# Layer with gated linear attention, convolution branch and product-key memory lookup

A Trainium2 kernel in raw Bass, and a series of changes to it. Each change is traced through the code, then its result is given.

The sync engine streams weight slabs into the slots of `raw`; the scalar engine and the vector engine split each tile into `w_hi` and `w_lo`, and the tensor engine multiplies both with the activations into PSUM banks. The pool sets up constants, counted to 15 in `consts`, and later gathers rows of `pk_u` and `pk_v` into `u_ring` (8 slots) and `v_ring` (4 slots). In the memory part an item is one token block and one head: the scalar engine copies its `scores` into `stage`, `search` on the vector engine finds 16 indices, `dot` uses the gathered `u` rows, and `sum_v` on the tensor engine adds the `v` rows weighted by `diag`. The five instruction streams are ordered by semaphores alone, with counts computed from the item, tile or block number, which may be a loop variable.

## The inputs

The reference program's inputs, by name, type and shape:

~~~text
x: float32 [1, 512, 1024]
p: float32 [1, 1, 512, 256]
w_in: float32 [1, 1024, 9216]
lb_param: float32 [2, 1024]
hg_norm_g: float32 [1, 1024]
conv_w: float32 [1, 3, 1024]
conv_b: float32 [1, 1024]
w_branch_a: float32 [1, 1024, 1024]
w_branch_b: float32 [1, 1024, 1024]
w_out: float32 [1, 1024, 1024]
ln1_g: float32 [1, 1024]
ln1_b: float32 [1, 1024]
pk_w_q: float32 [1, 1024, 2048]
pk_sub_keys: float32 [1, 8, 2, 128, 128]
pk_u: float32 [1, 16384, 1024]
pk_v: float32 [1, 16384, 1024]
ln2_g: float32 [1, 1024]
ln2_b: float32 [1, 1024]
ple_w_gate: float32 [1, 1024, 1024]
ple_w_proj: float32 [1, 256, 1024]
~~~

## The kernel

This version passes the check below. Parts that the changes do not touch are left out, as marked.

~~~python
from contextlib import ExitStack
import concourse.bass as bass
import numpy as np
from concourse import mybir
P = 128
F32 = mybir.dt.float32
F32R = mybir.dt.float32r
U32 = mybir.dt.uint32
ALU = mybir.AluOpType
ACT = mybir.ActivationFunctionType
AX_X = mybir.AxisListType.X
def build(nc, x, p, w_in, lb_param, hg_norm_g, conv_w, conv_b, w_branch_a, w_branch_b, w_out,
          ln1_g, ln1_b, pk_w_q, pk_sub_keys, pk_u, pk_v, ln2_g, ln2_b, ple_w_gate, ple_w_proj, out):
    SEQ, D = x.shape[1], x.shape[2]
    TB = SEQ // P
    KT = D // P
    HEADS = lb_param.shape[1] // P
    CH = 64
    NCH = SEQ // CH
    PKH = pk_sub_keys.shape[1]
    NK = pk_sub_keys.shape[3]
    TOPK = 16
    ALPHA = 2.0 ** 0.25
    LN_EPS, RMS_EPS = 1e-5, 1e-6
    CW = 2 * P
    PLE = p.shape[3]
    UR, VR, DR = 8, 4, 4
    ITEMS = TB * PKH
    PIECES = [(0, 1), (1, TB)]
# ... lines 30 to 32 left out
    with ctx:
        K = 1024
        at = nc.sbuf_base + (-nc.sbuf_base) % 64
        def place(name, shape, dt, offset):
            return nc.alloc_sbuf_tensor_at(name, [P] + shape, dt, offset=offset)
# ... lines 38 to 54 left out
        def scratch(name, shape, offset, dt=F32):
            return place(name, shape, dt, offset)
# ... lines 57 to 88 left out
        def small(name, shape, dt=F32):
            t = place(name, shape, dt, misc[0])
            misc[0] += -(-int(np.prod(shape)) * 4 // 32) * 32
            return t
        ident = small("ident", [P])
        NV = 2 * HEADS + HEADS + 3 * KT + KT
# ... lines 95 to 102 left out
        u_ring = place("u_ring", [UR, D], F32, o_ring)
        v_ring = place("v_ring", [VR, D], F32, o_ring + UR * 4 * K)
        qhT = [place("qhT0", [2, SEQ - P], F32, o_ring + UR * 4 * K),
               place("qhT1", [2, SEQ - P], F32, o_mix + 16 * K)]
        ln1 = place("ln1", [2, D], F32, o_ln)
# ... lines 108 to 116 left out
        cand = small("cand", [TOPK * TOPK])
        hot = small("hot", [TOPK * TOPK])
        best = small("best", [2, TOPK])
        best_i = small("best_i", [2, TOPK], U32)
        top = small("top", [TOPK])
        pos = small("pos", [TOPK], U32)
        pos_hi, pos_lo = small("pos_hi", [TOPK], U32), small("pos_lo", [TOPK], U32)
        sel = small("sel", [2, TOPK])
        idx = small("idx", [2, TOPK], U32)
        idx_v = small("idx_v", [2, TOPK], U32)
        top_e = small("top_e", [TOPK])
        e_sum, e_rec = small("e_sum", [1]), small("e_rec", [1])
        weight = small("weight", [2, TOPK])
        dots = small("dots", [2, TOPK])
        gelu = small("gelu", [TOPK])
        coef = small("coef", [TOPK])
        iota16 = small("iota16", [TOPK])
        diag = small("diag", [DR, P])
        stats = small("stats", [2, 6])
# ... lines 136 to 139 left out
        psum = ctx.enter_context(nc.psum_tensor("psum", [P, 8, 512], F32))
        B = [psum[:, i, :] for i in range(8)]
        x_cur = psum[:, 2:4, :].rearrange("p a d -> p (a d)")
        def sem(name):
            return ctx.enter_context(nc.semaphore(name))
        x_in = [sem(f"x_in{b}") for b in range(TB)]
        vecs_in = sem("vecs_in")
        raw_in = [sem(f"raw_in{i}") for i in range(4)]
        consts = sem("consts")
        vec_t = sem("vec_t")
        lb_step = sem("lb_step")
# ... lines 151 to 169 left out
        x1_cur = sem("x1_cur")
        u_in = [sem(f"u_in{i}") for i in range(UR)]
        v_in = [sem(f"v_in{i}") for i in range(VR)]
        u_used, v_used, diag_done = sem("u_used"), sem("v_used"), sem("diag_done")
        staged, tk, exp_done, idx_done, idxv_done = sem("staged"), sem("tk"), sem("exp_done"), sem("idx_done"), sem("idxv_done")
        rec_done, weight_done, gelu_done, coef_done = sem("rec_done"), sem("weight_done"), sem("gelu_done"), sem("coef_done")
        acc_out = sem("acc_out")
        fin_in, p_in = sem("fin_in"), sem("p_in")
        x2_step, x2_var, x2_rstd, x2_done = sem("x2_step"), sem("x2_var"), sem("x2_rstd"), sem("x2_done")
        x2_tr, x2T_done, p_tr, pT_done = sem("x2_tr"), sem("x2T_done"), sem("p_tr"), sem("pT_done")
        g_mm, g_sig, p_mm, fin_step, x3_done = sem("g_mm"), sem("g_sig"), sem("p_mm"), sem("fin_step"), sem("x3_done")
        block = ctx.enter_context(nc.Block())
        TK, TK_DIFF = 25, 17
        JOB_AT = [4, 10, 14]
        CONSTS = 15
        wait_regs = {}
        def wait_apart(eng, semaphore, value):
            if not isinstance(value, int):
                if eng not in wait_regs:
                    wait_regs[eng] = eng.alloc_register("wait_value")
                eng.reg_mov(wait_regs[eng], value)
                value = wait_regs[eng]
                eng.wait_ge(consts, CONSTS)
            eng.wait_ge(semaphore, value)
        Q, FZ, IV, OG, CB, CC, CHH, GA, GB = [i * D for i in range(9)]
        A_SECT = [FZ, Q, IV, OG]
        C_SECT = [CHH, CC, CB]
        G_SECT = [GA, GB]
        A_UNITS = 4 * HEADS
        C_UNITS = 3 * KT
        G_SLOT = [3, 0]
        def unit_a(h, j):
            return 4 * h + j
        def unit_c(c, j):
            return A_UNITS + 3 * c + j
        def unit_g(c, j):
            return A_UNITS + C_UNITS + 2 * c + j
        T_CHUNKS = 4 + 4 + 4 + PKH
        RAW_LOADS = [3 * (KT // 2), 2 * (KT // 2), 2 * (KT // 2)]
        def t_chunk(pc, m):
            n = T_CHUNKS * pc + m
            slot = (n + 1) % 3
            return n, slot, RAW_LOADS[slot] + n // 3 + 1
        def blocks(pc):
            return range(*PIECES[pc])
        def t_base(pc):
            return sum(16 + 6 * len(blocks(q)) + 4 * PKH for q in range(pc))
        def use_merge(pc, c, i):
            return t_base(pc) + 4 * c + i
        def use_out(pc, c, b):
            return t_base(pc) + 16 + len(blocks(pc)) * c + b - blocks(pc)[0]
        def use_turn(pc, b, kh):
            return t_base(pc) + 16 + 4 * len(blocks(pc)) + 2 * (b - blocks(pc)[0]) + kh
        def use_query(pc, h, i):
            return t_base(pc) + 16 + 6 * len(blocks(pc)) + 4 * h + i
        def chunk_end(n):
            pc, m = divmod(n, T_CHUNKS)
            if m < 8:
                return use_merge(pc, m // 2, 2 * (m % 2) + 1) + 1
            if m < 12:
                return use_out(pc, m - 8, blocks(pc)[-1]) + 1
            return use_query(pc, m - 12, 1) + 1
        def t_reader(r):
            pc = 0 if r < t_base(1) else 1
            n_dve, n_act = 16 + 4 * len(blocks(pc)), 2 * len(blocks(pc)) + 4 * PKH
            before_dve = sum(16 + 4 * len(blocks(q)) for q in range(pc))
            before_act = sum(2 * len(blocks(q)) + 4 * PKH for q in range(pc))
            i = r - t_base(pc)
            return (t_dve, before_dve + i + 1) if i < n_dve else (t_act, before_act + i - n_dve + 1)
        @block.sync
        def _(sp):
# ... lines 241 to 246 left out
                           (conv_b.rearrange("a (c k) -> (a c) k", k=P), KT)):
                sp.dma_start(vec_rows[rows:rows + n, :], src).then_inc(vecs_in, 16)
                rows += n
            def load(slot, col):
                sp.dma_start(raw[:, slot], w_in_v[:, :, bass.ds(col, CW)]).then_inc(raw_in[slot], 16)
            for j in range(4):
                load(j, A_SECT[j])
            with sp.Fori(1, HEADS // 2) as hp:
                for j in range(4):
                    wait_apart(sp, lo_done, 8 * hp - 8 + 5 + j)
                    load(j, A_SECT[j] + hp * CW)
            for j in range(3):
                sp.wait_ge(lo_done, unit_a(HEADS - 1, j) + 1)
                load(j, C_SECT[j])
            sp.wait_ge(lo_done, unit_a(HEADS - 1, 3) + 1)
            load(G_SLOT[0], GA)
            with sp.Fori(1, KT // 2) as cp:
                for j in range(3):
                    wait_apart(sp, lo_done, 6 * cp - 6 + A_UNITS + 3 + j + 1)
                    load(j, C_SECT[j] + cp * CW)
            sp.wait_ge(lo_done, unit_c(KT - 1, 0) + 1)
            load(G_SLOT[1], GB)
            with sp.Fori(1, KT // 2) as cp:
                for j in range(2):
                    wait_apart(sp, lo_done, 4 * cp - 4 + A_UNITS + C_UNITS + 2 + j + 1)
                    load(G_SLOT[j], G_SECT[j] + cp * CW)
            def tail_load(pc, m, w, col):
                n, slot, _ = t_chunk(pc, m)
                if n < 3:
                    sp.wait_ge(lo_done, (unit_g(KT - 1, 1), unit_c(KT - 1, 1), unit_c(KT - 1, 2))[slot] + 1)
                else:
                    sp.wait_ge(t_done, chunk_end(n - 3))
                sp.dma_start(raw[:, slot], w.rearrange("(k p) n -> p k n", p=P)[:, :, col:col + CW]).then_inc(
                    raw_in[slot], 16)
            def tail_loads(pc):
                for c in range(4):
                    tail_load(pc, 2 * c, w_branch_a[0], c * CW)
                    tail_load(pc, 2 * c + 1, w_branch_b[0], c * CW)
                    if pc == 0 and c == 0:
                        sp.wait_ge(oT_done, HEADS)
                        for i, g in enumerate((ln1_g, ln1_b)):
                            sp.dma_start(ln1[:, i, :], g[0].partition_broadcast(P)).then_inc(ln1_in, 16)
                        sp.wait_ge(lo_done, unit_g(KT - 1, 0) + 1)
                        sp.dma_start(keysT[:], pk_sub_keys[0].rearrange("h s k d -> k (h s) d")).then_inc(keys_in, 16)
                for c in range(4):
# ... lines 292 to 295 left out
            tail_loads(1)
            sp.wait_ge(t_done, use_query(1, 0, 0))
            sp.dma_start(w_gate[:], ple_w_gate[0].rearrange("(k p) n -> p k n", p=P)).then_inc(fin_in, 16)
            sp.wait_ge(t_done, t_base(2))
            sp.wait_ge(*t_reader(t_base(2) - 1))
            sp.dma_start(w_ple[:], ple_w_proj[0].rearrange("(k p) n -> p k n", p=P)).then_inc(fin_in, 16)
            for i, g in enumerate((ln2_g, ln2_b)):
# ... lines 303 to 305 left out
            def store(b):
                sp.wait_ge(x3_done, b + 1)
                sp.dma_start(ov[:, bass.ds(b, 1), :].rearrange("p a d -> p (a d)"), x2[:]).then_inc(stored, 16)
            def load_p(b):
                sp.dma_start(p_sb[:], pv[:, bass.ds(b, 1), :].rearrange("p a d -> p (a d)")).then_inc(p_in, 16)
            load_p(0)
            with sp.Fori(0, TB - 1) as b:
# ... lines 313 to 317 left out
        def _(pool):
            pool.memset(ident[:], 0.0).then_inc(consts, 1)
            pool.memset(causal[:], 1.0).then_inc(consts, 1)
            pool.memset(ones[:], 1.0 / P).then_inc(consts, 1)
            pool.memset(chunk_mask[:], 1.0).then_inc(consts, 1)
            pool.memset(u_pad[:, 0:2], 0.0).then_inc(consts, 1)
            pool.memset(k_even[:], 0.0).then_inc(consts, 1)
            pool.memset(k_odd[:], 0.0).then_inc(consts, 1)
            pool.memset(att[:], 0.0).then_inc(consts, 1)
            pool.memset(eps_rms[:], RMS_EPS).then_inc(consts, 1)
            pool.memset(eps_ln[:], LN_EPS).then_inc(consts, 1)
            pool.wait_ge(consts, 10)
            pool.affine_select(out=ident[:], in_=ident[:], compare_op=ALU.not_equal, fill=1.0, base=0,
                               pattern=[[-1, P]], channel_multiplier=1).then_inc(consts, 1)
            pool.affine_select(out=causal[:], in_=causal[:], compare_op=ALU.is_ge, fill=0.0, base=0,
                               pattern=[[1, P]], channel_multiplier=-1).then_inc(consts, 1)
            pool.memset(chunk_mask[:].rearrange("p (c t) -> p c t", t=CH)[:, :, 0:1], 0.0).then_inc(consts, 1)
            pool.wait_ge(consts, 13)
            pool.memset(causal[0:CH, CH:P], 0.0).then_inc(consts, 1)
            pool.iota(iota16[:], [[1, TOPK]], base=0, channel_multiplier=0,
                      allow_small_or_imprecise_dtypes=True).then_inc(consts, 1)
            u_rows, v_rows = pk_u[0], pk_v[0]
            def gather_u(i, s, j):
                if not (isinstance(i, int) and 16 * i + j < UR):
                    wait_apart(pool, u_used, TOPK * i + j - UR + 1)
                pool.indirect_dma_start(u_ring[:, j % UR, :], None, u_rows,
                                        bass.IndirectOffsetOnAxis(idx[:, s, j:j + 1], 0)).then_inc(u_in[j % UR], 16)
            def gather_v(g, s, j):
                if not (isinstance(g, int) and 16 * g + j < VR):
                    wait_apart(pool, v_used, TOPK * g + j - VR + 1)
                pool.indirect_dma_start(v_ring[:, j % VR, :], None, v_rows,
                                        bass.IndirectOffsetOnAxis(idx_v[:, s, j:j + 1], 0)).then_inc(v_in[j % VR], 16)
            def keep_idx(g, s):
                pool.tensor_copy(idx_v[:, s, :], idx[:, s, :]).then_inc(idxv_done, 1)
                wait_apart(pool, idxv_done, g + 1)
            def item(i, s):
                first = isinstance(i, int) and i == 0
                wait_apart(pool, idx_done, i + 1)
                if not first:
                    keep_idx(i - 1, 1 - s)
                for j in range(TOPK):
                    gather_u(i, s, j)
                    if not first:
                        gather_v(i - 1, 1 - s, j)
            pool.wait_ge(keys_done, 4)
            for h in range(PKH):
                item(h, h % 2)
            with pool.Fori(PKH // 2, ITEMS // 2) as ip:
                item(2 * ip, 0)
                item(2 * ip + 1, 1)
            keep_idx(ITEMS - 1, 1)
            for j in range(TOPK):
                gather_v(ITEMS - 1, 1, j)
        @block.scalar
        def _(act):
            act.wait_ge(lb_step, 3)
            nc.scalar.activation(lb_e[:].rearrange("p a h -> p (a h)"), lb_e[:].rearrange("p a h -> p (a h)"),
                                 ACT.Exp).then_inc(lb_step, 1)
            for k in range(KT):
                act.wait_ge(x_tr, k + 1)
                nc.scalar.activation(xTh[:, k, :], B[k][:], ACT.Copy).then_inc(xh_done, 1)
            def hi(n, s, kind_slot, half, loads):
                act.wait_ge(raw_in[kind_slot], 16 * loads)
                if not (isinstance(n, int) and n < 2):
                    act.wait_ge(unit_done, n - 1)
                nc.scalar.activation(w_hi[:, s], raw[:, kind_slot, :, half * P:half * P + P],
                                     ACT.Copy).then_inc(hi_done, 1)
            def rms_tail(h):
                act.wait_ge(rms_done, h + 1)
                if not (isinstance(h, int) and h < 1):
                    act.wait_ge(oT_done, h)
                nc.scalar.activation(rms_ln[:], B[4][:], ACT.Ln, bias=eps_rms[:, 0:1]).then_inc(rln_done, 1)
                act.wait_ge(rln_done, h + 1)
                nc.scalar.activation(rms_r[:], rms_ln[:], ACT.Exp, scale=-0.5).then_inc(rr_done, 1)
            def og_sigmoid(h):
                act.wait_ge(unit_done, unit_a(h, 3) + 1)
                if not (isinstance(h, int) and h < 1):
                    act.wait_ge(ogs_done, h)
                nc.scalar.activation(sg_og[:], B[3][:], ACT.Sigmoid).then_inc(sgo_done, 1)
            def forget(h):
                act.wait_ge(unit_done, unit_a(h, 0) + 1)
                if not (isinstance(h, int) and h < 1):
                    act.wait_ge(kend_done, h)
                nc.scalar.activation(sg_pos[:], B[0][:], ACT.Sigmoid).then_inc(f_sig, 1)
                nc.scalar.activation(sg_neg[:], B[0][:], ACT.Sigmoid, scale=-1.0).then_inc(f_sig, 1)
# ... lines 403 to 410 left out
            def exps(h, s):
                act.wait_ge(f_sig, 2 * h + 2)
                nc.scalar.activation(log_f[:], sg_pos[:], ACT.Ln, bias=lb[:, bass.ds(h, 1)],
                                     scale=one_lb[:, bass.ds(h, 1)]).then_inc(lnf_done, 1)
                act.wait_ge(cum_done, h + 1)
                nc.scalar.activation(e_pos[:, s], bcum[:], ACT.Exp).then_inc(ep_done, 1)
# ... lines 417 to 419 left out
            def v_out(h):
                act.wait_ge(unit_done, unit_a(h, 2) + 1)
                nc.scalar.activation(vT_sb[:], B[2][:], ACT.Copy).then_inc(vT_done, 1)
            def square(g):
                act.wait_ge(o_done, g + 1)
                nc.scalar.activation(o_sq[:], B[5][:], ACT.Square).then_inc(sq_done, 1)
            def a_loads(h):
                return (h // 2 + 1) if isinstance(h, int) else None
# ... lines 428 to 451 left out
            L = HEADS // 2
# ... lines 453 to 471 left out
            C = KT // 2
# ... lines 473 to 479 left out
            def gate_out(c, j):
                act.wait_ge(unit_done, unit_g(c, j) + 1)
                t = (gaT, gbT)[j]
                nc.scalar.activation(t[:, c, :], B[3 + j][:], ACT.Sigmoid).then_inc(gate_done, 1)
            def gate_tile(c, s, la, lb_, next_hi):
                hi(unit_g(c, 1), 1, G_SLOT[1], s, lb_)
                gate_out(c, 0)
                next_hi()
                gate_out(c, 1)
# ... lines 489 to 502 left out
            def rstd_of(b):
                act.wait_ge(ln_var, b + 1)
                nc.scalar.activation(rstd[:, 0:1], mean_var[:, 1:2], ACT.Ln, bias=eps_ln[:, 0:1]).then_inc(ln_rstd, 1)
                act.wait_ge(ln_rstd, 2 * b + 1)
                nc.scalar.activation(rstd[:, 1:2], rstd[:, 0:1], ACT.Exp, scale=-0.5).then_inc(ln_rstd, 1)
            def turn_out(pc, b):
                for kh in range(2):
                    r = use_turn(pc, b, kh)
                    act.wait_ge(t_done, r + 1)
                    nc.scalar.activation(oT[:, 4 * kh:4 * kh + 4, b * P:(b + 1) * P],
                                         B[4 + r % 4][:].rearrange("p (k t) -> p k t", t=P),
                                         ACT.Copy).then_inc(t_act, 1)
            def query_out(pc, h):
                bs = blocks(pc)
                n = P * len(bs)
                for i in range(4):
                    r = use_query(pc, h, i)
                    act.wait_ge(t_done, r + 1)
                    if i < 2:
                        o = qhT[pc][:, i, 0:n]
                        src = B[4 + r % 4][:, 0:n]
                    else:
                        o = scores[:, bs[0]:bs[0] + len(bs), h, i - 2, :]
                        src = B[4 + r % 4][:, 0:n].rearrange("p (b k) -> p b k", k=NK)
                    nc.scalar.activation(o, src, ACT.Copy).then_inc(t_act, 1)
            def stage_scores(i, bh):
                if not (isinstance(i, int) and i < 1):
                    act.wait_ge(idx_done, i)
                if isinstance(i, int) and i < 2 * PKH:
                    act.wait_ge(*t_reader(use_query(i // PKH, i % PKH, 3)))
                else:
                    act.wait_ge(*t_reader(t_base(2) - 1))
                nc.scalar.activation(stage[:].rearrange("p a k -> p (a k)"), bh, ACT.Copy).then_inc(staged, 1)
            sc_items = scores[:].rearrange("p b h a k -> p (b h) (a k)")
            def exps_of(i):
                act.wait_ge(tk, TK * i + TK_DIFF)
                if not (isinstance(i, int) and i < 1):
                    act.wait_ge(weight_done, i)
                nc.scalar.activation(top_e[:], top_e[:], ACT.Exp, accum_out=e_sum[:, 0:1]).then_inc(exp_done, 1)
            def x_current(b):
                if not (isinstance(b, int) and b < 1):
                    act.wait_ge(u_used, TOPK * PKH * b)
                for i in range(2):
                    nc.scalar.activation(B[2 + i][:], x_sb[:, bass.ds(b, 1), i * 512:(i + 1) * 512].rearrange("p a d -> p (a d)"),
                                         ACT.Copy).then_inc(x1_cur, 1)
            def gelu_of(g, s):
                act.wait_ge(u_used, TOPK * g + TOPK)
                if not (isinstance(g, int) and g < 1):
                    act.wait_ge(coef_done, g)
                nc.scalar.activation(gelu[:], dots[:, s, :], ACT.Gelu).then_inc(gelu_done, 1)
            def make_diag(g, j):
                if j == 0:
                    act.wait_ge(coef_done, g + 1)
                if not (isinstance(g, int) and TOPK * g + j < DR):
                    act.wait_ge(v_used, TOPK * g + j - DR + 1)
                nc.scalar.activation(diag[:, j % DR, :], ident[:], ACT.Copy, scale=coef[:, j:j + 1]).then_inc(diag_done, 1)
            def item(i, s, tail_h=None, start=None, last=False, finish=None):
                if start is not None:
                    x_current(start)
                if not (isinstance(i, int) and i < 1):
                    gelu_of(i - 1, 1 - s)
                for j in range(TOPK):
                    if not (isinstance(i, int) and i < 1):
                        make_diag(i - 1, j)
                    if j == 3 and not last:
                        exps_of(i + 1)
                    if j == 2 and finish is not None:
                        fin_rstd(finish)
                    if finish is not None:
                        fin_steps(finish, j)
                    if tail_h is not None:
                        tail_jobs(tail_h, j)
                    if j == 10 and not (last or (isinstance(i, int) and i >= ITEMS - 2)):
                        stage_scores(i + 2, sc_items[:, bass.ds(i + 2, 1), :].rearrange("p a k -> p (a k)"))
            def tail_jobs(h, j):
                if h == 3 and j in JOB_AT:
                    b = 1 + JOB_AT.index(j)
                    rstd_of(b)
                    turn_out(1, b)
                if h >= 4 and j in JOB_AT[0:2]:
                    query_out(1, 2 * (h - 4) + JOB_AT.index(j))
            def fin_rstd(b):
                act.wait_ge(x2_var, b + 1)
                nc.scalar.activation(rstd[:, 0:1], mean_var[:, 1:2], ACT.Ln, bias=eps_ln[:, 0:1]).then_inc(x2_rstd, 1)
                act.wait_ge(x2_rstd, 2 * b + 1)
                nc.scalar.activation(rstd[:, 1:2], rstd[:, 0:1], ACT.Exp, scale=-0.5).then_inc(x2_rstd, 1)
# ... lines 589 to 632 left out
        def _(dve):
            V = nc.vector
# ... lines 635 to 652 left out
            def lo(n, s, slot, half):
                dve.wait_ge(hi_done, n + 1)
                V.tensor_tensor(w_lo[:, s], raw[:, slot, :, half * P:half * P + P],
                                w_hi[:, s].bitcast(F32), ALU.subtract).then_inc(lo_done, 1)
            def og_out(h, s):
                dve.wait_ge(sgo_done, h + 1)
                V.tensor_tensor(og_silu[:, s], B[3][:], sg_og[:], ALU.mult).then_inc(ogs_done, 1)
            def final(h, s):
                dve.wait_ge(rr_done, h + 1)
                V.scalar_tensor_tensor(out=o_norm[:], in0=B[5][:], scalar=vecs[:, bass.ds(2 * HEADS + h, 1)],
                                       in1=rms_r[:], op0=ALU.mult, op1=ALU.mult).then_inc(on_done, 1)
                dve.wait_ge(on_done, h + 1)
                dve.wait_ge(ogs_done, h + 1)
                V.tensor_tensor(oT[:, h, :], o_norm[:], og_silu[:, s], ALU.mult).then_inc(oT_done, 1)
            def mask(g):
                wait_apart(dve, a_done, g + 1)
                V.copy_predicated(att[:], causal[:].bitcast(U32).unsqueeze(1).to_broadcast([P, TB, P]),
                                  B[4][:].rearrange("p (b i) -> p b i", b=TB)).then_inc(att_done, 1)
            def cumulate(h):
                dve.wait_ge(lnf_done, h + 1)
                V.tensor_tensor_scan(bcum[:], chunk_mask[:], log_f[:], 0.0, ALU.mult, ALU.add).then_inc(cum_done, 1)
                dve.wait_ge(cum_done, h + 1)
                bc = bcum[:].rearrange("p (c t) -> p c t", t=CH)
                V.tensor_tensor(tail_e[:].rearrange("p (c t) -> p c t", t=CH), bc,
                                bc[:, :, CH - 1:CH].to_broadcast([P, NCH, CH]), ALU.subtract).then_inc(dif_done, 1)
            def qk(h, s):
                one = one_lb[:, bass.ds(h, 1)]
                dve.wait_ge(en_done, h + 1)
                V.scalar_tensor_tensor(out=ke[:, s], in0=sg_neg[:], scalar=one, in1=e_neg[:],
# ... lines 682 to 733 left out
                def w(j):
                    return vecs[:, bass.ds(v0 + j * KT + c, 1)]
# ... lines 736 to 764 left out
            def merge(pc, c):
# ... lines 766 to 775 left out
                for i in range(2):
                    k = 2 * c + i
                    dve.wait_ge(*t_reader(use_merge(pc, c, 2 + i)))
                    V.tensor_tensor(gaT[:, k, t], gaT[:, k, t], gbT[:, k, t], ALU.add).then_inc(merged, 1)
            def residual(pc, c, b):
                r = use_out(pc, c, b)
                dve.wait_ge(t_done, r + 1)
                xs = x_sb[:, b, c * CW:(c + 1) * CW]
                V.scalar_tensor_tensor(out=xs, in0=xs, scalar=ALPHA, in1=B[4 + r % 4][:, 0:CW],
                                       op0=ALU.mult, op1=ALU.add).then_inc(t_dve, 1)
            def norm(n, src, dst, gb, step, var, rst, done):
                for i in range(2):
                    V.bn_stats(stats[:, i, :], src[:, i * 512:(i + 1) * 512]).then_inc(step, 1)
                wait_apart(dve, step, 4 * n + 2)
                V.bn_aggr(mean_var[:], stats[:].rearrange("p a s -> p (a s)")).then_inc(var, 1)
                dve.wait_ge(rst, 2 * n + 2)
                V.tensor_scalar(dst, src, mean_var[:, 0:1], rstd[:, 1:2], ALU.subtract, ALU.mult).then_inc(step, 1)
                dve.wait_ge(step, 4 * n + 3)
                V.tensor_tensor(dst, dst, gb[:, 0, :], ALU.mult).then_inc(step, 1)
                dve.wait_ge(step, 4 * n + 4)
                V.tensor_tensor(dst, dst, gb[:, 1, :], ALU.add).then_inc(done, 1)
            def norm1(pc, b):
                dve.wait_ge(*t_reader(use_out(pc, 3, b)))
                if b == 0:
                    dve.wait_ge(ln1_in, 32)
                norm(b, x_sb[:, b, :], x_sb[:, b, :], ln1, ln_step, ln_var, ln_rstd, x1_done)
            LOWEST = float(np.finfo(np.float32).min)
            def row(t, k):
                return t.unsqueeze(2).to_broadcast([P, TOPK, k])
            def col(t, k):
                return t.unsqueeze(1).to_broadcast([P, k, TOPK])
            def search(i, s):
                base = TK * i
                hot_hi = hot[:].rearrange("p (a b) -> p a b", b=TOPK)
                hot_lo = stage[:].rearrange("p a k -> p (a k)").rearrange("p (a b) -> p a b", b=TOPK)
                wait_apart(dve, staged, i + 1)
                for a in range(2):
                    V.max(best[:, a, 0:8], stage[:, a]).then_inc(tk, 1)
                for a in range(2):
                    wait_apart(dve, tk, base + 1 + a)
                    V.max_index(best_i[:, a, 0:8], best[:, a, 0:8], stage[:, a]).then_inc(tk, 1)
                for a in range(2):
                    wait_apart(dve, tk, base + 3 + a)
                    V.match_replace(stage[:, a], best[:, a, 0:8], stage[:, a], LOWEST).then_inc(tk, 1)
                for a in range(2):
                    wait_apart(dve, tk, base + 5 + a)
                    V.max(best[:, a, 8:16], stage[:, a]).then_inc(tk, 1)
                for a in range(2):
                    wait_apart(dve, tk, base + 7 + a)
                    V.max_index(best_i[:, a, 8:16], best[:, a, 8:16], stage[:, a]).then_inc(tk, 1)
                dve.wait_ge(tk, base + 8)
                V.tensor_tensor(cand[:].rearrange("p (a b) -> p a b", b=TOPK), row(best[:, 0], TOPK),
                                col(best[:, 1], TOPK), ALU.add).then_inc(tk, 1)
                wait_apart(dve, tk, base + 11)
                V.max(top[:, 0:8], cand[:]).then_inc(tk, 1)
                wait_apart(dve, tk, base + 12)
                V.max_index(pos[:, 0:8], top[:, 0:8], cand[:]).then_inc(tk, 1)
                wait_apart(dve, tk, base + 13)
                V.match_replace(cand[:], top[:, 0:8], cand[:], LOWEST).then_inc(tk, 1)
                wait_apart(dve, tk, base + 14)
                V.max(top[:, 8:16], cand[:]).then_inc(tk, 1)
                wait_apart(dve, tk, base + 15)
                V.max_index(pos[:, 8:16], top[:, 8:16], cand[:]).then_inc(tk, 1)
                V.tensor_scalar(top_e[:], top[:], top[:, 0:1], None, ALU.subtract).then_inc(tk, 1)
                dve.wait_ge(tk, base + 16)
                V.tensor_scalar(pos_hi[:], pos[:], 4, None, ALU.logical_shift_right).then_inc(tk, 1)
                V.tensor_scalar(pos_lo[:], pos[:], TOPK - 1, None, ALU.bitwise_and).then_inc(tk, 1)
                dve.wait_ge(tk, base + 18)
                V.tensor_tensor(hot_hi, row(pos_hi[:], TOPK), col(iota16[:], TOPK), ALU.is_equal).then_inc(tk, 1)
                dve.wait_ge(tk, base + 19)
                V.tensor_tensor(hot_lo, row(pos_lo[:], TOPK), col(iota16[:], TOPK), ALU.is_equal).then_inc(tk, 1)
                dve.wait_ge(tk, base + 20)
                V.tensor_tensor(hot_hi, hot_hi, col(best_i[:, 0], TOPK), ALU.mult).then_inc(tk, 1)
                dve.wait_ge(tk, base + 21)
                V.tensor_tensor(hot_lo, hot_lo, col(best_i[:, 1], TOPK), ALU.mult).then_inc(tk, 1)
                dve.wait_ge(tk, base + 22)
                V.reduce_sum(sel[:, 0], hot_hi, AX_X).then_inc(tk, 1)
                dve.wait_ge(tk, base + 23)
                V.reduce_sum(sel[:, 1], hot_lo, AX_X).then_inc(tk, 1)
                dve.wait_ge(tk, base + 25)
                if not (isinstance(i, int) and i < 2):
                    dve.wait_ge(idxv_done, i - 1)
                V.scalar_tensor_tensor(out=idx[:, s], in0=sel[:, 0], scalar=float(NK), in1=sel[:, 1],
                                       op0=ALU.mult, op1=ALU.add).then_inc(idx_done, 1)
            def weights(i, s):
                dve.wait_ge(exp_done, i + 1)
                V.reciprocal(e_rec[:], e_sum[:]).then_inc(rec_done, 1)
                dve.wait_ge(rec_done, i + 1)
                V.tensor_scalar(weight[:, s], top_e[:], e_rec[:, 0:1], None, ALU.mult).then_inc(weight_done, 1)
            def coefs(g, s):
                dve.wait_ge(gelu_done, g + 1)
                dve.wait_ge(weight_done, g + 1)
                if not (isinstance(g, int) and g < 1):
                    dve.wait_ge(diag_done, TOPK * g)
                V.tensor_tensor(coef[:], gelu[:], weight[:, s], ALU.mult).then_inc(coef_done, 1)
            def dot(i, s, j):
                dve.wait_ge(u_in[j % UR], 32 * i + 16 * (j // UR) + 16)
                V.tensor_tensor_reduce(u_ring[:, j % UR, :], u_ring[:, j % UR, :], x_cur[:], 1.0, 0.0, ALU.mult,
                                       ALU.add, dots[:, s, j:j + 1]).then_inc(u_used, 1)
            def fin_sum(b):
                dve.wait_ge(v_used, TOPK * PKH * b + TOPK * PKH)
                if not (isinstance(b, int) and b < 1):
                    dve.wait_ge(stored, 16 * b)
# ... lines 879 to 882 left out
            def fin_norm(b):
                dve.wait_ge(acc_out, 2 * b + 2)
                dve.wait_ge(fin_in, 64)
                norm(b, x2[:], x2[:], ln2, x2_step, x2_var, x2_rstd, x2_done)
# ... lines 887 to 903 left out
            def item(i, s, tail_h=None, start=None, last=False, finish=None):
                if start is not None:
                    dve.wait_ge(x1_cur, 2 * start + 2)
                for j in range(TOPK):
                    dot(i, s, j)
                    if j == 1 and not (isinstance(i, int) and i < 1):
                        coefs(i - 1, 1 - s)
                    if j == 1 and finish is not None:
                        fin_sum(finish)
                        fin_norm(finish)
                    if j == 1 and not last:
                        search(i + 1, 1 - s)
                    if j == 6 and not last:
                        weights(i + 1, 1 - s)
                    if tail_h is not None:
                        tail_jobs(tail_h, j)
                if finish is not None:
                    fin_out(finish)
# ... lines 922 to 928 left out
            for h in range(PKH):
                item(h, h % 2, tail_h=h, start=0 if h == 0 else None)
            with dve.Fori(1, TB - 1) as b:
                item(PKH * b, 0, start=b)
                item(PKH * b + 1, 1, finish=b - 1)
                with dve.Fori(1, PKH // 2) as hp:
                    item(PKH * b + 2 * hp, 0)
                    item(PKH * b + 2 * hp + 1, 1)
            i0 = ITEMS - PKH
            item(i0, 0, start=TB - 1)
            item(i0 + 1, 1, finish=TB - 2)
            with dve.Fori(1, PKH // 2 - 1) as hp:
                item(i0 + 2 * hp, 0)
                item(i0 + 2 * hp + 1, 1)
            item(ITEMS - 2, 0)
            item(ITEMS - 1, 1, last=True)
            coefs(ITEMS - 1, 1)
            fin_sum(TB - 1)
            fin_norm(TB - 1)
            fin_out(TB - 1)
        @block.tensor
        def _(pe):
            T = nc.tensor
            pe.wait_ge(consts, CONSTS)
            pe.wait_ge(vecs_in, 64)
            T.transpose(B[0][:, 0:NV], vec_rows[0:NV, :], ident[0:NV, 0:NV]).then_inc(vec_t, 1)
            for b in range(TB):
                pe.wait_ge(x_in[b], 16)
            for k in range(KT):
                if k == 0:
                    pe.wait_ge(lb_step, 1)
                for b in range(TB):
                    last = T.transpose(B[k][:, b * P:(b + 1) * P], x_sb[:, b, k * P:(k + 1) * P], ident[:])
                last.then_inc(x_tr, 1)
            pe.wait_ge(xl_done, KT)
            def unit(n, s, bk):
                pe.wait_ge(lo_done, n + 1)
                for k in range(KT):
                    for i, (w, xx) in enumerate(((w_hi, xTh), (w_lo, xTh), (w_hi, xTl))):
                        last = T.matmul(B[bk][:], w[:, s, k, :], xx[:, k, :], start=(k == 0 and i == 0),
                                        stop=(k == KT - 1 and i == 2))
                last.then_inc(unit_done, 1)
            def turn(g, s):
# ... lines 972 to 985 left out
                for b in range(TB):
                    t = slice(b * P, (b + 1) * P)
                    last = T.matmul(B[4][:, t], ke[:, s, t], qe[:, s, t], start=True, stop=True)
                last.then_inc(a_done, 1)
            def intra(g):
                pe.wait_ge(att_done, g + 1)
# ... lines 992 to 1003 left out
            def inter(g, s):
                pe.wait_ge(st_done, (NCH - 1) * g + NCH - 1)
                for c in range(1, NCH):
                    t = slice(c * CH, (c + 1) * CH)
                    last = T.matmul(B[5][:, t], state[:, c - 1], qe[:, s, t], start=False, stop=(c == NCH - 1),
                                    skip_group_check=True)
                last.then_inc(o_done, 1)
            def mean_square(g):
                pe.wait_ge(sq_done, g + 1)
                T.matmul(B[4][:], ones[:], o_sq[:], start=True, stop=True).then_inc(rms_done, 1)
# ... lines 1014 to 1083 left out
            def t_free(r):
                if r >= 4:
                    pe.wait_ge(*t_reader(r - 4))
            def merge(pc, c):
                bs = blocks(pc)
                t = slice(bs[0] * P, (bs[-1] + 1) * P)
                n = P * len(bs)
                for ab, src in enumerate((oT, ycT)):
                    _, slot, loads = t_chunk(pc, 2 * c + ab)
                    pe.wait_ge(raw_in[slot], 16 * loads)
                    if pc == 0 and c == 0:
                        pe.wait_ge((oT_done, yc_done)[ab], KT)
# ... lines 1096 to 1102 left out
            def out_chunk(pc, c):
                _, slot, loads = t_chunk(pc, 8 + c)
                pe.wait_ge(raw_in[slot], 16 * loads)
                pe.wait_ge(merged, KT * pc + KT)
                for b in blocks(pc):
# ... lines 1108 to 1122 left out
            def query(pc, h):
# ... lines 1124 to 1126 left out
                _, slot, loads = t_chunk(pc, 12 + h)
                pe.wait_ge(raw_in[slot], 16 * loads)
                if h == 0:
                    pe.wait_ge(*t_reader(use_turn(pc, bs[-1], 1)))
                    pe.wait_ge(keys_done, 4)
                for a in range(2):
# ... lines 1133 to 1138 left out
                for a in range(2):
                    r = use_query(pc, h, 2 + a)
                    t_free(r)
                    pe.wait_ge(*t_reader(use_query(pc, h, a)))
                    for i in range(len(bs)):
                        last = T.matmul(B[4 + r % 4][:, i * P:(i + 1) * P], qhT[pc][:, a, i * P:(i + 1) * P],
                                        keysT[:, 2 * h + a, :], start=True, stop=True)
                    last.then_inc(t_done, 1)
            def sum_v(g, j, first=False, final=False):
                pe.wait_ge(v_in[j % VR], 64 * g + 16 * (j // VR) + 16)
                pe.wait_ge(diag_done, TOPK * g + j + 1)
                for i in range(2):
                    last = T.matmul(B[i][:], diag[:, j % DR, :], v_ring[:, j % VR, i * 512:(i + 1) * 512],
                                    start=first, stop=final, skip_group_check=True)
                last.then_inc(v_used, 1)
            def fin_steps(b, j):
                if j == 5:
                    if isinstance(b, int) and b == 0:
                        pe.wait_ge(*t_reader(t_base(2) - 1))
                        pe.wait_ge(fin_in, 64)
                    pe.wait_ge(x2_done, b + 1)
# ... lines 1160 to 1192 left out
            def item(i, s, tail_h=None, finish=None, first=False, final=False):
                if finish is not None:
                    pe.wait_ge(acc_out, 2 * finish + 2)
                for j in range(TOPK):
                    if not (isinstance(i, int) and i < 1):
                        sum_v(i - 1, j, first and j == 0, final and j == TOPK - 1)
                    if finish is not None:
                        fin_steps(finish, j)
                    if tail_h is not None:
                        tail_jobs(tail_h, j)
# ... lines 1203 to 1221 left out
_INS = ["x", "p", "w_in", "lb_param", "hg_norm_g", "conv_w", "conv_b", "w_branch_a", "w_branch_b", "w_out",
        "ln1_g", "ln1_b", "pk_w_q", "pk_sub_keys", "pk_u", "pk_v", "ln2_g", "ln2_b", "ple_w_gate", "ple_w_proj"]
def kernel(**inputs):
# ... lines 1225 to 1230 left out
    for name in _INS:
        a = _np.ascontiguousarray(inputs[name])
        arrays[f"in_{name}"] = a
        args.append(nc.dram_tensor(f"in_{name}", a.shape, _mybir.dt.from_np(a.dtype), kind="ExternalInput").ap())
    out = nc.dram_tensor("out_x", inputs["x"].shape, F32, kind="ExternalOutput").ap()
# ... lines 1236 to 1239 left out
~~~

## The check

Each version is built for the chip and then run in the instruction-level simulator with its race detector on. The run must end, and the outputs must be finite and agree with the reference within bounds. A version can fail by a data race (a PSUM bank conflict among them), a semaphore race, a deadlock, NaN or inf, wrong values, a read of memory that it has not written, or a refusal by the build. The simulator fills memory that was never written with NaN and refuses most reads of bytes that still belong to an earlier tile.

## Change 1, to the kernel above

~~~diff
--- before.py
+++ after.py
@@ -812,16 +812,16 @@
                 for a in range(2):
                     V.max(best[:, a, 0:8], stage[:, a]).then_inc(tk, 1)
                 for a in range(2):
-                    wait_apart(dve, tk, base + 1 + a)
+                    dve.wait_ge(tk, base + 1 + a)
                     V.max_index(best_i[:, a, 0:8], best[:, a, 0:8], stage[:, a]).then_inc(tk, 1)
                 for a in range(2):
-                    wait_apart(dve, tk, base + 3 + a)
+                    dve.wait_ge(tk, base + 3 + a)
                     V.match_replace(stage[:, a], best[:, a, 0:8], stage[:, a], LOWEST).then_inc(tk, 1)
                 for a in range(2):
-                    wait_apart(dve, tk, base + 5 + a)
+                    dve.wait_ge(tk, base + 5 + a)
                     V.max(best[:, a, 8:16], stage[:, a]).then_inc(tk, 1)
                 for a in range(2):
-                    wait_apart(dve, tk, base + 7 + a)
+                    dve.wait_ge(tk, base + 7 + a)
                     V.max_index(best_i[:, a, 8:16], best[:, a, 8:16], stage[:, a]).then_inc(tk, 1)
                 dve.wait_ge(tk, base + 8)
                 V.tensor_tensor(cand[:].rearrange("p (a b) -> p a b", b=TOPK), row(best[:, 0], TOPK),
~~~

In the first half of `search`, four `wait_apart(dve, tk, ...)` calls become plain `dve.wait_ge` calls with the same counts. Two things are to be checked: whether each `tk` wait, given as an expression of the loop variable, still holds its instruction until the needed write of `best` or `stage` has completed, and whether the vector engine's reads of `iota16` stay ordered behind the pool's writes counted in `consts`.

`search` raises `tk` 25 times, equal to `TK = 25`, so `base = TK * i` is where item `i` begins. The first `V.max` pair brings it to `base + 2`, the `V.max_index` pair to 4, the `V.match_replace` pair to 6, the second `V.max` pair to 8. The waits `base + 1 + a`, `base + 3 + a`, `base + 5 + a` and `base + 7 + a` name half `a`'s instruction of the pair before; VectorE's queue is strict FIFO (the Trainium skill, "PSUM — Partial Sum Buffer"), so that increment is half `a`'s own. The untouched `dve.wait_ge(tk, base + 8)` takes a loop expression in the same form, so each new wait holds at the same number.

Writing `iota16` is the pool's 15th `consts` increment. `pe.wait_ge(consts, CONSTS)` is the tensor engine's first wait; `query_out(0, 0)` waits for that engine's `t_done`, `stage_scores` for item 0 waits for `t_act >= 6` from `query_out`, and `search` waits for `staged`. Later searches follow that wait on the same engine, so each read of `iota16` comes after its write.

Verdict: it passes the check.

Result: the version passed the check.

## Change 2, to the kernel above

~~~diff
--- before.py
+++ after.py
@@ -262,7 +262,8 @@
             load(G_SLOT[0], GA)
             with sp.Fori(1, KT // 2) as cp:
                 for j in range(3):
-                    wait_apart(sp, lo_done, 6 * cp - 6 + A_UNITS + 3 + j + 1)
+                    sp.wait_ge(lo_done, 6 * cp - 6 + A_UNITS + 3 + j + 1)
+                    sp.wait_ge(raw_in[j], 16)
                     load(j, C_SECT[j] + cp * CW)
             sp.wait_ge(lo_done, unit_c(KT - 1, 0) + 1)
             load(G_SLOT[1], GB)
~~~

In the `C_SECT` load loop of the sync engine, `wait_apart` on `lo_done` becomes a plain wait with the same count, followed by a wait for `raw_in[j]` to reach 16. Two things are to be checked: whether the `lo_done` count covers the last reads of `raw` slot `j` before `load` overwrites it, and whether `raw_in[j]` reaches 16 without the load that this wait precedes.

A slot of `raw` holds `CW` = 256 columns, two tiles of 128. Load `cp` replaces tiles `2 * cp - 2` and `2 * cp - 1` of its section. The last of these is unit `unit_c(2 * cp - 1, j)`, and one more than that number is `A_UNITS + 6 * cp - 3 + j + 1`, exactly the awaited count: `A_UNITS + 4` for `cp` = 1 and `j` = 0. Its `lo_done` increment comes from `lo`, which reads `raw` and has waited for `hi_done` of the same unit, so the scalar engine's read in `hi` is finished too. Both readers are done before `load` overwrites the slot.

The loop `for j in range(4):` with `load(j, A_SECT[j])` gives each slot 16 with no wait inside it. `hi` also waits for `16 * loads` before any unit counted in `lo_done`. The added wait is therefore met on arrival and closes no circle.

The dropped `consts` wait guarded nothing here: `load` moves `w_in` into `raw`, and the earlier `A_SECT` loop has taken the sync engine past that wait.

Verdict: it passes the check.

Result: the version passed the check.

## Change 3, on top of change 1

~~~diff
--- before.py
+++ after.py
@@ -181,16 +181,6 @@
         block = ctx.enter_context(nc.Block())
         TK, TK_DIFF = 25, 17
         JOB_AT = [4, 10, 14]
-        CONSTS = 15
-        wait_regs = {}
-        def wait_apart(eng, semaphore, value):
-            if not isinstance(value, int):
-                if eng not in wait_regs:
-                    wait_regs[eng] = eng.alloc_register("wait_value")
-                eng.reg_mov(wait_regs[eng], value)
-                value = wait_regs[eng]
-                eng.wait_ge(consts, CONSTS)
-            eng.wait_ge(semaphore, value)
         Q, FZ, IV, OG, CB, CC, CHH, GA, GB = [i * D for i in range(9)]
         A_SECT = [FZ, Q, IV, OG]
         C_SECT = [CHH, CC, CB]
@@ -253,7 +243,8 @@
                 load(j, A_SECT[j])
             with sp.Fori(1, HEADS // 2) as hp:
                 for j in range(4):
-                    wait_apart(sp, lo_done, 8 * hp - 8 + 5 + j)
+                    sp.wait_ge(lo_done, 8 * hp - 8 + 5 + j)
+                    sp.wait_ge(raw_in[j], 16)
                     load(j, A_SECT[j] + hp * CW)
             for j in range(3):
                 sp.wait_ge(lo_done, unit_a(HEADS - 1, j) + 1)
@@ -262,13 +253,15 @@
             load(G_SLOT[0], GA)
             with sp.Fori(1, KT // 2) as cp:
                 for j in range(3):
-                    wait_apart(sp, lo_done, 6 * cp - 6 + A_UNITS + 3 + j + 1)
+                    sp.wait_ge(lo_done, 6 * cp - 6 + A_UNITS + 3 + j + 1)
+                    sp.wait_ge(raw_in[j], 16)
                     load(j, C_SECT[j] + cp * CW)
             sp.wait_ge(lo_done, unit_c(KT - 1, 0) + 1)
             load(G_SLOT[1], GB)
             with sp.Fori(1, KT // 2) as cp:
                 for j in range(2):
-                    wait_apart(sp, lo_done, 4 * cp - 4 + A_UNITS + C_UNITS + 2 + j + 1)
+                    sp.wait_ge(lo_done, 4 * cp - 4 + A_UNITS + C_UNITS + 2 + j + 1)
+                    sp.wait_ge(raw_in[G_SLOT[j]], 16)
                     load(G_SLOT[j], G_SECT[j] + cp * CW)
             def tail_load(pc, m, w, col):
                 n, slot, _ = t_chunk(pc, m)
@@ -339,20 +332,20 @@
             u_rows, v_rows = pk_u[0], pk_v[0]
             def gather_u(i, s, j):
                 if not (isinstance(i, int) and 16 * i + j < UR):
-                    wait_apart(pool, u_used, TOPK * i + j - UR + 1)
+                    pool.wait_ge(u_used, TOPK * i + j - UR + 1)
                 pool.indirect_dma_start(u_ring[:, j % UR, :], None, u_rows,
                                         bass.IndirectOffsetOnAxis(idx[:, s, j:j + 1], 0)).then_inc(u_in[j % UR], 16)
             def gather_v(g, s, j):
                 if not (isinstance(g, int) and 16 * g + j < VR):
-                    wait_apart(pool, v_used, TOPK * g + j - VR + 1)
+                    pool.wait_ge(v_used, TOPK * g + j - VR + 1)
                 pool.indirect_dma_start(v_ring[:, j % VR, :], None, v_rows,
                                         bass.IndirectOffsetOnAxis(idx_v[:, s, j:j + 1], 0)).then_inc(v_in[j % VR], 16)
             def keep_idx(g, s):
                 pool.tensor_copy(idx_v[:, s, :], idx[:, s, :]).then_inc(idxv_done, 1)
-                wait_apart(pool, idxv_done, g + 1)
+                pool.wait_ge(idxv_done, g + 1)
             def item(i, s):
                 first = isinstance(i, int) and i == 0
-                wait_apart(pool, idx_done, i + 1)
+                pool.wait_ge(idx_done, i + 1)
                 if not first:
                     keep_idx(i - 1, 1 - s)
                 for j in range(TOPK):
@@ -665,7 +658,8 @@
                 dve.wait_ge(ogs_done, h + 1)
                 V.tensor_tensor(oT[:, h, :], o_norm[:], og_silu[:, s], ALU.mult).then_inc(oT_done, 1)
             def mask(g):
-                wait_apart(dve, a_done, g + 1)
+                dve.wait_ge(a_done, g + 1)
+                dve.wait_ge(consts, 15)
                 V.copy_predicated(att[:], causal[:].bitcast(U32).unsqueeze(1).to_broadcast([P, TB, P]),
                                   B[4][:].rearrange("p (b i) -> p b i", b=TB)).then_inc(att_done, 1)
             def cumulate(h):
@@ -786,7 +780,7 @@
             def norm(n, src, dst, gb, step, var, rst, done):
                 for i in range(2):
                     V.bn_stats(stats[:, i, :], src[:, i * 512:(i + 1) * 512]).then_inc(step, 1)
-                wait_apart(dve, step, 4 * n + 2)
+                dve.wait_ge(step, 4 * n + 2)
                 V.bn_aggr(mean_var[:], stats[:].rearrange("p a s -> p (a s)")).then_inc(var, 1)
                 dve.wait_ge(rst, 2 * n + 2)
                 V.tensor_scalar(dst, src, mean_var[:, 0:1], rstd[:, 1:2], ALU.subtract, ALU.mult).then_inc(step, 1)
@@ -808,7 +802,7 @@
                 base = TK * i
                 hot_hi = hot[:].rearrange("p (a b) -> p a b", b=TOPK)
                 hot_lo = stage[:].rearrange("p a k -> p (a k)").rearrange("p (a b) -> p a b", b=TOPK)
-                wait_apart(dve, staged, i + 1)
+                dve.wait_ge(staged, i + 1)
                 for a in range(2):
                     V.max(best[:, a, 0:8], stage[:, a]).then_inc(tk, 1)
                 for a in range(2):
@@ -826,15 +820,15 @@
                 dve.wait_ge(tk, base + 8)
                 V.tensor_tensor(cand[:].rearrange("p (a b) -> p a b", b=TOPK), row(best[:, 0], TOPK),
                                 col(best[:, 1], TOPK), ALU.add).then_inc(tk, 1)
-                wait_apart(dve, tk, base + 11)
+                dve.wait_ge(tk, base + 11)
                 V.max(top[:, 0:8], cand[:]).then_inc(tk, 1)
-                wait_apart(dve, tk, base + 12)
+                dve.wait_ge(tk, base + 12)
                 V.max_index(pos[:, 0:8], top[:, 0:8], cand[:]).then_inc(tk, 1)
-                wait_apart(dve, tk, base + 13)
+                dve.wait_ge(tk, base + 13)
                 V.match_replace(cand[:], top[:, 0:8], cand[:], LOWEST).then_inc(tk, 1)
-                wait_apart(dve, tk, base + 14)
+                dve.wait_ge(tk, base + 14)
                 V.max(top[:, 8:16], cand[:]).then_inc(tk, 1)
-                wait_apart(dve, tk, base + 15)
+                dve.wait_ge(tk, base + 15)
                 V.max_index(pos[:, 8:16], top[:, 8:16], cand[:]).then_inc(tk, 1)
                 V.tensor_scalar(top_e[:], top[:], top[:, 0:1], None, ALU.subtract).then_inc(tk, 1)
                 dve.wait_ge(tk, base + 16)
@@ -949,7 +943,7 @@
         @block.tensor
         def _(pe):
             T = nc.tensor
-            pe.wait_ge(consts, CONSTS)
+            pe.wait_ge(consts, 15)
             pe.wait_ge(vecs_in, 64)
             T.transpose(B[0][:, 0:NV], vec_rows[0:NV, :], ident[0:NV, 0:NV]).then_inc(vec_t, 1)
             for b in range(TB):
~~~

`wait_apart` and `CONSTS` are removed, every use becomes a plain wait, and waits on `raw_in` in the load loops and on `consts` in `mask` are added. Two things are to be checked: whether the vector engine's reads of `causal` and `iota16` are ordered behind the pool's writes, and whether each wait given a loop expression still stops its engine at the same count.

The pool raises `consts` 15 times: ten memsets, two `affine_select`, the `chunk_mask` column (13), the corner of `causal` (14) and `iota16` (15). There it waits only for `consts` 10 and 13, so 15 is reached. `mask` waits for 15 ahead of `copy_predicated`, so `causal` is final. For `iota16`, the tensor engine's first wait is `pe.wait_ge(consts, 15)`; `query_out` waits for its `t_done`, `stage_scores` for `t_act`, and `search` for `staged`, so every read comes after the write.

The removed helper moved an expression into a register and waited for that value; `dve.wait_ge(tk, base + 8)` passes such an expression directly. The counts are unchanged: `TOPK * i + j - UR + 1` is 16i + j - 7, one past the previous user of that `u_ring` slot, and `4 * n + 2` covers both `bn_stats`. The `consts` wait it added on the sync engine and pool guarded no operand of the loads and gathers. The new `raw_in` waits ask for 16, which the four opening loads give to slots 0 to 3, so none blocks.

Verdict: it passes the check.

Result: the version passed the check.

## Change 4, on top of change 3

~~~diff
--- before.py
+++ after.py
@@ -123,7 +123,7 @@
         pos_hi, pos_lo = small("pos_hi", [TOPK], U32), small("pos_lo", [TOPK], U32)
         sel = small("sel", [2, TOPK])
         idx = small("idx", [2, TOPK], U32)
-        idx_v = small("idx_v", [2, TOPK], U32)
+        idx_v = small("idx_v", [TOPK], U32)
         top_e = small("top_e", [TOPK])
         e_sum, e_rec = small("e_sum", [1]), small("e_rec", [1])
         weight = small("weight", [2, TOPK])
@@ -335,13 +335,13 @@
                     pool.wait_ge(u_used, TOPK * i + j - UR + 1)
                 pool.indirect_dma_start(u_ring[:, j % UR, :], None, u_rows,
                                         bass.IndirectOffsetOnAxis(idx[:, s, j:j + 1], 0)).then_inc(u_in[j % UR], 16)
-            def gather_v(g, s, j):
+            def gather_v(g, j):
                 if not (isinstance(g, int) and 16 * g + j < VR):
                     pool.wait_ge(v_used, TOPK * g + j - VR + 1)
                 pool.indirect_dma_start(v_ring[:, j % VR, :], None, v_rows,
-                                        bass.IndirectOffsetOnAxis(idx_v[:, s, j:j + 1], 0)).then_inc(v_in[j % VR], 16)
+                                        bass.IndirectOffsetOnAxis(idx_v[:, j:j + 1], 0)).then_inc(v_in[j % VR], 16)
             def keep_idx(g, s):
-                pool.tensor_copy(idx_v[:, s, :], idx[:, s, :]).then_inc(idxv_done, 1)
+                pool.tensor_copy(idx_v[:], idx[:, s, :]).then_inc(idxv_done, 1)
                 pool.wait_ge(idxv_done, g + 1)
             def item(i, s):
                 first = isinstance(i, int) and i == 0
@@ -351,7 +351,7 @@
                 for j in range(TOPK):
                     gather_u(i, s, j)
                     if not first:
-                        gather_v(i - 1, 1 - s, j)
+                        gather_v(i - 1, j)
             pool.wait_ge(keys_done, 4)
             for h in range(PKH):
                 item(h, h % 2)
@@ -360,7 +360,7 @@
                 item(2 * ip + 1, 1)
             keep_idx(ITEMS - 1, 1)
             for j in range(TOPK):
-                gather_v(ITEMS - 1, 1, j)
+                gather_v(ITEMS - 1, j)
         @block.scalar
         def _(act):
             act.wait_ge(lb_step, 3)
~~~

`idx_v` shrinks from two slots to one, and `keep_idx` and `gather_v` use that one slot for every item. Two things are to be checked: whether all `gather_v` transfers of item `g - 1` have read their indices from `idx_v` before `keep_idx` writes those of item `g`, and whether the `idxv_done` wait orders that copy before the first `gather_v` of item `g`.

In `item(1, 1)` the pool issues `gather_v(0, j)` for `j` = 0 to 15. The last of them waits for `v_used` to reach 0 + 15 - 4 + 1 = 12, so `sum_v(0, 0)` to `sum_v(0, 11)` have run. `sum_v(0, 8)` waited for `v_in[0]` at 48. The transfer for `j` = 12 takes `v_in[0]` to 64, and the wait for 64 belongs to `sum_v(0, 12)`, which a count of 12 does not include.

`item(2, 0)` then waits for `idx_done` at 3 and calls `keep_idx(1, 1)`, which writes all 16 columns of `idx_v`. That `idx_done` count comes from `search(2)`, whose own waits are on `staged`, `tk` and `idxv_done`, none of them a count of `v` transfers. Transfers 12 to 15 of item 0 read their indices from columns 12 to 15 of the same single slot, and no count shows them complete. The copy is an unordered write over `idx_v`, first met at column 12.

The other direction holds: `pool.wait_ge(idxv_done, g + 1)` follows the copy and precedes the first `gather_v` of that item. The overwrite remains a data race.

Verdict: it fails with a data race.

Result: the version failed with a data race.

~~~text
RaceCondition: Single-core race (core 0)
WRITE(idx_v_121) without proper synchronization with prior op READ(idx_v_121) that updates v_in0 to 64, but this WRITE only waited on v_in0 >= 48.
Prior Instruction I-568 :  PL DMACopy out=[dt.float32@v_ring_98_set:[[4096, 128], [1, 1024]]] in=[dt.float32@in_pk_v_set:[[1024, 16384], [1, 1024]], dt.uint32@idx_v_121_set+12:[[16, 128], [1, 1]], R[Pool_last_index_566]] queue=qPoolDynamic mode=Copy oob_is_err=True cce_op=AluOpType.bypass single_packet=False ant_dge_precooked=False  update:S[v_in0]+=16
Current Instruction I-594 :  PL TensorCopy wait:S[idx_done]>=3 out=[dt.uint32@idx_v_121_set:[[16, 128], [1, 16]]] in=[dt.uint32@idx_120_set+16:[[32, 128], [1, 16]]]  update:S[idxv_done]++1
~~~

## Change 5, to the kernel above

~~~diff
--- before.py
+++ after.py
@@ -344,15 +344,15 @@
                                         bass.IndirectOffsetOnAxis(idx[:, s, j:j + 1], 0)).then_inc(u_in[j % UR], 16)
             def gather_v(g, s, j):
                 if not (isinstance(g, int) and 16 * g + j < VR):
-                    wait_apart(pool, v_used, TOPK * g + j - VR + 1)
+                    pool.wait_ge(v_used, TOPK * g + j - VR + 1)
                 pool.indirect_dma_start(v_ring[:, j % VR, :], None, v_rows,
                                         bass.IndirectOffsetOnAxis(idx_v[:, s, j:j + 1], 0)).then_inc(v_in[j % VR], 16)
             def keep_idx(g, s):
                 pool.tensor_copy(idx_v[:, s, :], idx[:, s, :]).then_inc(idxv_done, 1)
-                wait_apart(pool, idxv_done, g + 1)
+                pool.wait_ge(idxv_done, g + 1)
             def item(i, s):
                 first = isinstance(i, int) and i == 0
-                wait_apart(pool, idx_done, i + 1)
+                pool.wait_ge(idx_done, i + 1)
                 if not first:
                     keep_idx(i - 1, 1 - s)
                 for j in range(TOPK):
~~~

On the pool engine, the `wait_apart` calls in `gather_v`, `keep_idx` and `item` become plain `pool.wait_ge` calls with the same counts, while `gather_u` keeps its own. Two things are to be checked: whether the plain waits on `v_used`, `idxv_done` and `idx_done` still protect `v_ring`, `idx_v` and `idx`, and whether no pool instruction after them depends on the dropped `consts` waits.

`gather_v(g, s, j)` waits for `v_used` at 16g + j - 3. The previous user of `v_ring` slot `j % 4` is transfer 16g + j - 4, whose `sum_v` makes exactly that count, so the slot has been read. `keep_idx(g, s)` overwrites the slot of item g - 2; before it the pool passed the wait of `gather_v(g - 1, ..., 15)`, 16(g - 1) + 12, which includes all 16 `sum_v` of item g - 2, each of which waited for its `v_in`. The wait `g + 1` on `idxv_done` then counts the new copy before the first gather reads it. `idx_done` at `i + 1` puts the index write of `search(i)` before `gather_u(i, s, j)`. The printed counts are the same ones, passed as expressions as in `dve.wait_ge(tk, base + 8)`.

With integer items the helper added no `consts` wait. On loop trips the instruction that now precedes the first `gather_u`'s helper is the copy in `keep_idx`, which reads `idx`. The pool's own use of constants, the `affine_select` pair, the `chunk_mask` column and the `causal` corner, stands behind its waits for 10 and 13.

Verdict: it passes the check.

Result: the version passed the check.
